# A change to a kernel

A Trainium2 kernel in Tile. Each change is traced through the code before it is run; then its result is given, and at the end why.

## The inputs

From the reference program:

~~~python
D_MODEL = 1024
BATCH = 1
SEQ = 1024
DEPTH = 2
HEAD_DIM = 64
ATTN_HEADS = 8
ATTN_KV_HEADS = 2
ATTN_GROUP = ATTN_HEADS // ATTN_KV_HEADS
WINDOW = 128
ATTN_BLOCK = 128
ROPE_THETA = 10000.0
RET_HEADS = 4
RET_DK = 64
RET_DV = 64
RET_CHUNK = 128
GLA_HEADS = 4
GLA_DK = 32
GLA_DV = 64
GLA_CHUNK = 64
GLA_GATE_RANK = 16
GLA_GATE_NORMALIZER = 16.0
EPS = 1e-6
ATTN_W = ATTN_HEADS * HEAD_DIM
RET_W = RET_HEADS * RET_DV
GLA_W = GLA_HEADS * GLA_DV
D_MIX = ATTN_W + RET_W + GLA_W
IN_SIZES = (
    ATTN_HEADS * HEAD_DIM, ATTN_KV_HEADS * HEAD_DIM, ATTN_KV_HEADS * HEAD_DIM, ATTN_W,
    RET_HEADS * RET_DK, RET_HEADS * RET_DK, RET_HEADS * RET_DV, RET_W,
    GLA_HEADS * GLA_DK, GLA_HEADS * GLA_DK, GLA_HEADS * GLA_DV, GLA_W,
    GLA_GATE_RANK,
)
D_IN = sum(IN_SIZES)
IN_SPLITS = [int(s) for s in np.cumsum(IN_SIZES)[:-1]]
kernel_name = "hymba_style_swa_retention_gla_hybrid"
_drawn_inputs = setup_inputs
def setup_inputs(seed: int = 0) -> dict:
    key = jax.random.key(seed)
    ks = jax.random.split(key, 16)
    f32 = jnp.float32
    x = jax.random.normal(ks[0], (BATCH, SEQ, D_MODEL), f32)
    c = jax.random.normal(ks[1], (BATCH, D_MODEL), f32)
    positions = jnp.broadcast_to(jnp.arange(SEQ, dtype=jnp.int32)[None, :], (BATCH, SEQ))
    w_mod = jax.random.normal(ks[2], (DEPTH, D_MODEL, 3 * D_MODEL), f32) * (0.5 * D_MODEL ** -0.5)
    b_mod = jax.random.normal(ks[3], (DEPTH, 3 * D_MODEL), f32) * 0.01
    pre_norm_gain = 1.0 + 0.02 * jax.random.normal(ks[4], (DEPTH, D_MODEL), f32)
    post_norm_gain = 1.0 + 0.02 * jax.random.normal(ks[5], (DEPTH, D_MODEL), f32)
    w_in = jax.random.normal(ks[6], (DEPTH, D_MODEL, D_IN), f32) * (D_MODEL ** -0.5)
    attn_sinks = 0.5 * jax.random.normal(ks[7], (DEPTH, ATTN_HEADS), f32)
    gla_gate_w = jax.random.normal(ks[8], (DEPTH, GLA_GATE_RANK, GLA_HEADS * GLA_DK), f32) * (GLA_GATE_RANK ** -0.5)
    gla_gate_b = 0.01 * jax.random.normal(ks[9], (DEPTH, GLA_HEADS * GLA_DK), f32)
    gla_norm_gain = 1.0 + 0.02 * jax.random.normal(ks[10], (DEPTH, GLA_DV), f32)
    w_out = jax.random.normal(ks[11], (DEPTH, D_MIX, D_MODEL), f32) * (D_MIX ** -0.5)
    return {"x": x, "c": c, "positions": positions, "w_mod": w_mod, "b_mod": b_mod,
            "pre_norm_gain": pre_norm_gain, "post_norm_gain": post_norm_gain, "w_in": w_in,
            "attn_sinks": attn_sinks, "gla_gate_w": gla_gate_w, "gla_gate_b": gla_gate_b,
            "gla_norm_gain": gla_norm_gain, "w_out": w_out}
def setup_inputs(seed=0):
    import zlib
    import numpy as np
    out = dict(_drawn_inputs(seed))
    spreads = {}
    factors = {'b_mod': 2.88,
     'pre_norm_gain': 3.588,
     'post_norm_gain': 6.445,
     'attn_sinks': 22.73,
     'gla_gate_b': 8.0,
     'gla_norm_gain': 8.0}
    for name, (base, spread) in spreads.items():
        noise = np.random.default_rng([zlib.crc32(name.encode()), seed]).standard_normal(out[name].shape)
        drawn = base * np.exp(spread * noise) if base else spread * noise
        out[name] = __import__('jax').numpy.asarray(drawn.astype(out[name].dtype))
    for name, factor in factors.items():
        out[name] = (out[name] * factor).astype(out[name].dtype)
    return out
~~~

## The kernel

This version passes the check below.

~~~python
import math
from contextlib import ExitStack
import numpy as np
import concourse.bass as bass
import concourse.tile as tile
from concourse import bass_utils, mybir
from concourse._compat import with_exitstack
F32 = mybir.dt.float32
F32R = mybir.dt.float32r
I32 = mybir.dt.int32
BF16 = mybir.dt.bfloat16
AF = mybir.ActivationFunctionType
ALU = mybir.AluOpType
AX = mybir.AxisListType
P = 128
D = 1024
S = 1024
DEPTH = 2
NT = S // P
NP_ = NT // 2
KT = D // P
EPS = 1e-6
AQ, AK, AV, AG = 0, 512, 640, 768
RQ, RK, RV, RG = 1280, 1536, 1792, 2048
GQ, GK, GV, GG, GA = 2304, 2432, 2560, 2816, 3072
D_IN = 3088
UNITS = [
    ("kv", AK), ("aq0", AQ), ("aq1", AQ + 256),
    ("gg", GG), ("rg", RG), ("gqk", GQ), ("gv", GV),
    ("rq", RQ), ("rk", RK), ("rv", RV),
    ("ag0", AG), ("ag1", AG + 256),
    ("o0", 0), ("o1", 256), ("o2", 512), ("o3", 768),
]
NU = len(UNITS)
UIDX = {n: i for i, (n, _) in enumerate(UNITS)}
LOG_CLAMP = -24.0
WIDE = ("kv", "gg", "gv", "rv", "o0")
def host_constants():
    f = np.float32
    c = {}
    c["ident"] = np.eye(P, dtype=f)
    i = np.arange(P)
    rope = np.power(f(10000.0), -np.arange(0, 64, 2, dtype=f) / f(64))
    ret = f(1.0) / np.power(f(10000.0), np.arange(32, dtype=f) / f(31))
    freq = np.concatenate([rope, ret]).astype(f)
    c["freq"] = np.broadcast_to(freq, (P, 64)).copy()
    c["causal"] = (i[:, None] <= i[None, :]).astype(f)
    c["mask2"] = ((i[:, None] <= i[None, :]) & (i[:, None] // 32 == i[None, :] // 32)).astype(f)
    c["curmask"] = (i[:, None] >= i[None, :]).astype(np.int32)
    sub = (i % 32) // 8
    c["slotmask"] = (sub[:, None] == np.arange(4)[None, :]).astype(f)
    gam = 1.0 - 2.0 ** (-5.0 - np.arange(4, dtype=np.float64))
    c["qdec"] = (gam[None, :] ** (i[:, None] + 1.0)).astype(f)
    c["kdec"] = (0.125 * gam[None, :] ** (-(i[:, None] + 1.0))).astype(f)
    cd = (gam ** 128.0)
    cdt = np.zeros((P, 2), f)
    for h in range(4):
        cdt[64 * (h % 2):64 * (h % 2) + 64, h // 2] = cd[h]
    c["cdt"] = cdt
    c["ones"] = np.ones((P, P), f)
    u = i[:, None]
    t = i[None, :]
    mats = []
    mats.append(((u >= 32 * (t // 32)) & (u <= t)).astype(f))
    for s in (1, 2, 3):
        mats.append(((u > t) & (u < 32 * s)).astype(f))
    def mid(pos, s, base):
        lo = base + 8 * s + 3
        return (u <= lo).astype(f) + 0.5 * (u == lo + 1)
    base = 32 * (t // 32)
    bcum = (u <= t).astype(f)
    mats.append((bcum - mid(t, sub[None, :], base)).astype(f))
    for s in range(4):
        m = mid(t, s, base) - bcum
        m = np.where((t % 32) < 8 * (s + 1), m, 0.0)
        mats.append(m.astype(f))
    mats.append(bcum.astype(f))
    mats.append((u > t).astype(f))
    c["tmats"] = np.stack(mats, 1)
    return c
CONSTS = host_constants()
NM = CONSTS["tmats"].shape[1]
CNAMES = list(CONSTS)
@with_exitstack
def trunk(ctx: ExitStack, tc: tile.TileContext, ins, cst, out):
    nc = tc.nc
    V, A, G, T = nc.vector, nc.scalar, nc.gpsimd, nc.tensor
    x_in, c_in, pos_in, w_mod, b_mod, pre_g, post_g, w_in, sinks, gw_in, gb_in, gn_in, w_out = [
        ins[n] for n in _INS
    ]
    cp = ctx.enter_context(tc.tile_pool(name="const", bufs=1))
    bp = ctx.enter_context(tc.tile_pool(name="big", bufs=NP_ + 2))
    gp = ctx.enter_context(tc.tile_pool(name="work", bufs=2))
    ps = ctx.enter_context(tc.tile_pool(name="psum", bufs=3, space=bass.MemoryType.PSUM))
    dr = ctx.enter_context(tc.tile_pool(name="dram", bufs=1, space=bass.MemoryType.DRAM))
    uid = [0]
    def nm(s):
        uid[0] += 1
        return f"{s}_{uid[0]}"
    def t2(dt=F32):
        return gp.tile([P, 512], dt, tag="t2", name=nm("t2"), bufs=B2)
    def t1(dt=F32):
        return gp.tile([P, 256], dt, tag="t1", name=nm("t1"), bufs=B1)
    def stage():
        return gp.tile([P, 512], F32, tag="st", name=nm("st"), bufs=BST)
    def small(w, dt=F32):
        return gp.tile([P, w], dt, tag="sm", name=nm("sm"), bufs=BS)
    def mm():
        return ps.tile([P, 512], F32, tag="mm", name=nm("mm"), bufs=MMB)
    def aux(dt=F32):
        return ps.tile([P, 512], dt, tag="aux", name=nm("aux"), bufs=8 - MMB)
    def f(ap):
        return ap.bitcast(F32)
    def h4(ap):
        return ap.rearrange("p (h q) -> p h q", h=4)
    clk = [0.0]
    jobs = []
    flags = {}
    def mult(dst, lhsT, rhs, start, stop):
        T.matmul(dst, lhsT, rhs, start=start, stop=stop)
        n = 1
        for d in rhs.shape[1:]:
            n *= d
        c = n / 2400.0
        if rhs.dtype == F32R:
            c = max(c, 0.107 if lhsT.shape[-1] > 64 else 0.055)
        else:
            c = max(4 * c, 0.21 if n > 2 else 0.03)
        clk[0] += c
    def transp(dst, src, idn):
        T.transpose(dst, src, idn)
        clk[0] += 0.056 if src.dtype == F32R else 0.109
    def job(gen):
        jobs.append([clk[0], None, gen])
    def flag(name, lat=0.0):
        flags[name] = clk[0] + lat
    def ready(j):
        need = j[1]
        if need is not None and need not in flags:
            return None
        return max(j[0], flags[need]) if need is not None else j[0]
    def step(j):
        try:
            y = next(j[2])
        except StopIteration:
            jobs.remove(j)
            return
        if isinstance(y, tuple):
            j[0], j[1] = clk[0] + y[0], y[1]
        else:
            j[0], j[1] = clk[0] + y, None
    def pump():
        moved = True
        while moved:
            moved = False
            for j in list(jobs):
                r = ready(j)
                if r is not None and r <= clk[0]:
                    step(j)
                    moved = True
                    break
    def await_flag(name):
        while name not in flags or flags[name] > clk[0]:
            pump()
            if name in flags and flags[name] <= clk[0]:
                break
            rs = [r for r in map(ready, jobs) if r is not None]
            if name in flags:
                rs.append(flags[name])
            assert rs, name
            clk[0] = max(clk[0], min(rs))
    def cload(name, dt=F32, eng=nc.sync):
        a = cst[name]
        t = cp.tile(list(a.shape), dt, name="c_" + name)
        eng.dma_start(t, a)
        return t
    c_nat = small(8)
    nc.sync.dma_start(c_nat, c_in.rearrange("o (p k) -> p (o k)", p=P))
    ident = cload("ident", eng=A)
    ones = cload("ones", eng=A)
    pos_i = gp.tile([8, P], I32, tag="row", name="posi", bufs=2)
    A.dma_start(pos_i, pos_in.rearrange("o (t p) -> (o t) p", p=P))
    freq = cload("freq", eng=A)
    c_act = cp.tile([P, 8], F32, name="c_act")
    th0 = small(8)
    A.activation(th0, c_nat, AF.Tanh, scale=0.5)
    V.scalar_tensor_tensor(c_act, th0, 1.0, c_nat, ALU.add, ALU.mult)
    V.tensor_scalar(c_act, c_act, 0.5, None, ALU.mult)
    identR = cp.tile([P, P], F32R, name="identR")
    V.tensor_copy(identR, ident)
    mhalf = cp.tile([P, 4], F32, name="mhalf")
    V.memset(mhalf, -0.5)
    xs = dr.tile([NT, P, D], F32, name="xs")
    mixS = dr.tile([NT, P, 2, KT, P], F32, name="mixS")
    aoS = dr.tile([NT, P, 4, P], F32, name="aoS")
    sgS = dr.tile([NT, P, 256], F32, name="sgS")
    srS = dr.tile([NT, P, 256], F32, name="srS")
    laS = dr.tile([NP_, P, 256], F32, name="laS")
    junk = cp.tile([P, 512], BF16, name="junk")
    modc = {}
    modg = {}
    def columns(pm, kk):
        tmp = t2()
        V.tensor_tensor(h4(tmp), h4(pm), ident.unsqueeze(1).to_broadcast((P, 4, P)), ALU.mult)
        col = small(4)
        V.tensor_reduce(col, h4(tmp), AX.X, ALU.add)
        return col
    def mod_rows(l, j, eng=nc.sync):
        rows = gp.tile([16, P], F32, tag="row", name=nm("rows"), bufs=2)
        eng.dma_start(rows[0:8, :], b_mod[l:l + 1, j * D:(j + 1) * D].rearrange("o (k p) -> (o k) p", p=P))
        eng.dma_start(rows[8:16, :], pre_g[l:l + 1, :].rearrange("o (k p) -> (o k) p", p=P))
        return rows
    def mod_rows_t(rows):
        pr = aux()
        transp(pr[:, 0:16], rows, ident[0:16, 0:16])
        rc = small(16)
        V.tensor_copy(rc, pr[:, 0:16])
        return rc
    def mod_cols(l, j, hh, pm, rc):
        res = modc[(l, j)]
        ks = slice(4 * hh, 4 * hh + 4)
        col = columns(pm, hh)
        if j == 0:
            V.tensor_tensor(res[:, ks], col, rc[:, ks], ALU.add)
        else:
            V.tensor_tensor(col, col, rc[:, ks], ALU.add)
            V.scalar_tensor_tensor(res[:, ks], col, 1.0, rc[:, 8 + 4 * hh:12 + 4 * hh], ALU.add, ALU.mult)
    def mod_tile(l, j):
        modc[(l, j)] = cp.tile([P, KT], F32, name=nm(f"mod{j}"), tag=f"mod{j}")
    def mod_first(rws, filler):
        wv = w_mod[0].rearrange("(p k) n -> p k n", k=KT)
        for j in range(2):
            mod_tile(0, j)
        rc = []
        shift, gain = modc[(0, 0)], modc[(0, 1)]
        def finish(hh, row, acc):
            pc = mm()
            for b in range(4):
                mult(pc[:, 4 + b:5 + b], acc[:, b * P:(b + 1) * P], ones[:, 0:1], True, True)
            for b in range(4):
                mult(pc[:, b:b + 1], row[0:1, b * P:(b + 1) * P], ones[0:1, 0:1], True, True)
            ks = slice(4 * hh, 4 * hh + 4)
            col = small(4)
            V.tensor_tensor(col, pc[:, 4:8], rc[1][:, ks], ALU.add)
            V.scalar_tensor_tensor(gain[:, ks], col, 1.0, rc[1][:, 8 + 4 * hh:12 + 4 * hh], ALU.add, ALU.mult)
            V.tensor_tensor(shift[:, ks], pc[:, 0:4], rc[0][:, ks], ALU.add)
            flag(("modh", 0, hh), 0.0)
        late = None
        for hh in range(2):
            wm = [bp.tile([P, KT, 512], F32, name=nm("wm"), tag="big") for _ in range(2)]
            acc = t2()
            pm = mm()
            for k in range(KT):
                if k % 2 == 0:
                    for j in range(2):
                        c0 = j * D + 512 * hh
                        nc.sync.dma_start(wm[j][:, k:k + 2, :], wv[:, k:k + 2, c0:c0 + 512])
                if k == 0:
                    V.tensor_scalar(acc, wm[1][:, k], c_act[:, k:k + 1], None, ALU.mult)
                else:
                    V.scalar_tensor_tensor(acc, wm[1][:, k], c_act[:, k:k + 1], acc, ALU.mult, ALU.add)
                mult(pm[0:1, :], c_act[:, k:k + 1], wm[0][:, k], k == 0, k == KT - 1)
                next(filler, None)
                if k == 3 and late:
                    rc.extend(mod_rows_t(r_) for r_ in rws)
                    finish(*late)
            row = gp.tile([1, 512], F32, tag="acc", name=nm("row"), bufs=1)
            A.activation(row, pm[0:1, :], AF.Copy)
            late = (hh, row, acc)
        finish(*late)
        pump()
    def mod_third(l, j):
        wv = w_mod[l].rearrange("(p k) n -> p k n", k=KT)
        if j < 2:
            mod_tile(l, j)
            rows = mod_rows(l, j)
            yield L["mod1"]
            rc = mod_rows_t(rows)
        else:
            res = cp.tile([P, D], F32, name=nm("modg"), tag="modg")
            modg[l] = res
        for hh in range(2):
            c0 = j * D + 512 * hh
            acc = gp.tile([P, 512], F32, tag="acc", name=nm("acc"), bufs=1)
            if j == 2:
                G.memset(acc, 0.0)
                nc.sync.dma_start(acc[0:1, :], b_mod[l:l + 1, c0:c0 + 512])
            for k in range(KT):
                wt = stage()
                nc.sync.dma_start(wt, wv[:, k, c0:c0 + 512])
                if k == 0 and j < 2:
                    V.tensor_scalar(acc, wt, c_act[:, k:k + 1], None, ALU.mult)
                else:
                    V.scalar_tensor_tensor(acc, wt, c_act[:, k:k + 1], acc, ALU.mult, ALU.add)
                yield L["mod2"]
            yield L["mod3"]
            pm = aux()
            mult(pm, ones, acc, True, True)
            if j < 2:
                mod_cols(l, j, hh, pm, rc)
                if j == 0:
                    flag(("modh", l, hh), L["mod4"])
            else:
                gain = stage()
                nc.sync.dma_start(gain, post_g[l:l + 1, 512 * hh:512 * hh + 512].to_broadcast((P, 512)))
                V.tensor_tensor(res[:, 512 * hh:512 * hh + 512], pm, gain, ALU.mult)
            yield L["mod5"]
        flag(("mod", l, j), L["mod6"])
    def mod_all(l, js, after=None):
        if after is not None:
            yield (0.0, after)
        for j in js:
            yield from mod_third(l, j)
    sincos = cp.tile([P, NT, 2, 64], F32, name="sincos")
    TWO_PI = 2.0 * math.pi
    def cw_consts(scale):
        rest = TWO_PI
        cs = []
        for _ in range(4):
            e = math.floor(math.log2(abs(rest))) if rest else 0
            q = 2.0 ** (e - 10)
            v = math.floor(rest / q) * q
            cs.append(v)
            rest -= v
        return [v * scale for v in cs]
    MAGIC = 1.5 * 2.0 ** 23
    posr = gp.tile([8, P], F32, tag="t1", name="posr", bufs=B1)
    V.tensor_copy(posr, pos_i)
    pposf = aux()
    transp(pposf[:, 0:8], posr, ident[0:8, 0:8])
    posf = small(8)
    V.tensor_copy(posf, pposf[:, 0:8])
    def tables():
        PIF = float(np.nextafter(np.float32(math.pi), np.float32(0)))
        ang = t2()
        V.tensor_tensor(ang.rearrange("p (t k) -> p t k", t=NT), posf.unsqueeze(2).to_broadcast((P, NT, 64)),
                        freq.unsqueeze(1).to_broadcast((P, NT, 64)), ALU.mult)
        yield
        nn = t2()
        V.tensor_scalar(nn, ang, 1.0 / (TWO_PI * 4096.0), MAGIC, ALU.mult, ALU.add)
        yield
        V.tensor_scalar(nn, nn, MAGIC, None, ALU.subtract)
        yield
        for cv in cw_consts(4096.0):
            V.scalar_tensor_tensor(ang, nn, -cv, ang, ALU.mult, ALU.add)
            yield
        for cc in range(2):
            n2 = t2()
            V.tensor_scalar(n2, ang, 1.0 / TWO_PI, 0.25 * cc, ALU.mult, ALU.add)
            yield
            V.tensor_scalar(n2, n2, MAGIC, None, ALU.add)
            yield
            V.tensor_scalar(n2, n2, MAGIC, None, ALU.subtract)
            yield
            red = t2()
            for i, cv in enumerate(cw_consts(1.0)):
                V.scalar_tensor_tensor(red, n2, -cv, red if i else ang, ALU.mult, ALU.add)
                yield
            if cc:
                V.tensor_scalar(red, red, math.pi / 2, None, ALU.add)
                yield
            V.tensor_scalar(red, red, PIF, -PIF, ALU.min, ALU.max)
            yield
            A.activation(sincos[:, :, cc, :], red.rearrange("p (t k) -> p t k", t=NT), AF.Sin)
            yield
    wtile = {}
    wnext = [0]
    def load_unit(gi):
        l, ui = divmod(gi, NU)
        name, c0 = UNITS[ui]
        src = w_out[l] if name[0] == "o" else w_in[l]
        wide = name in WIDE
        if wide:
            wt = bp.tile([P, 2, KT, 272], F32R, name=nm("ww"), tag="wide", bufs=1)
        else:
            wt = bp.tile([P, 2, KT, 256], F32R, name=nm("w"), tag="big")
        sv = src.rearrange("(k p) n -> p k n", p=P)
        for kc in range(KT // 2):
            st = stage().rearrange("p (k n) -> p k n", k=2)
            nc.sync.dma_start(st, sv[:, 2 * kc:2 * kc + 2, c0:c0 + 256])
            hi = wt[:, 0, 2 * kc:2 * kc + 2, 0:256]
            A.activation(hi, st, AF.Copy)
            E = G if kc in LO_POOL else V
            E.tensor_tensor(wt[:, 1, 2 * kc:2 * kc + 2, 0:256], st, f(hi), ALU.subtract)
        wtile[gi] = wt
        if name == "gg":
            gt = wt[:, :, :, 256:272]
            st = t1()
            sg = st[:, 0:128].rearrange("p (k n) -> p k n", k=KT)
            nc.sync.dma_start(sg, sv[:, :, GA:GA + 16])
            A.activation(gt[:, 0], sg, AF.Copy)
            V.tensor_tensor(gt[:, 1], sg, f(gt[:, 0]), ALU.subtract)
    def load_next(n=1):
        for _ in range(n):
            if wnext[0] < DEPTH * NU:
                load_unit(wnext[0])
                wnext[0] += 1
    def unit(l, name):
        return wtile[l * NU + UIDX[name]]
    PASSES = ((0, 0), (1, 0), (0, 1))
    def accum(dst, lhs_of, rhs_of):
        q = 0
        for a, b in PASSES:
            for k in range(KT):
                mult(dst, lhs_of(a, k), rhs_of(b, k), q == 0, q == 23)
                q += 1
                if q % CHUNK == 0:
                    pump()
    def project(dst, l, t, w, n=256):
        await_flag(("hT", l, t))
        c = slice((t % 2) * P, (t % 2) * P + P)
        h = hT[(l, t // 2)]
        accum(dst, lambda a, k: h[:, a, k, c], lambda b, k: w[:, b, k, 0:n])
    def rstd_of(ss, w, scale, eps):
        r = small(w)
        V.tensor_scalar(r, ss, scale, eps, ALU.mult, ALU.add)
        G.tensor_tensor(r, r, mhalf[:, :w], ALU.pow)
        return r
    def rstd2(ss):
        sst = small(1)
        V.tensor_tensor(sst, ss[:, 0:1], ss[:, 1:2], ALU.add)
        return rstd_of(sst, 1, 1.0 / D, EPS)
    hT = {}
    def pre(l, t, xt, early=False):
        p, tt = divmod(t, 2)
        if tt == 0:
            hT[(l, p)] = bp.tile([P, 2, KT, 256], F32R, name=nm("hT"), tag="big")
        h = hT[(l, p)]
        ss = small(2)
        for j in range(2):
            A.activation(junk, xt[j], AF.Square, accum_out=ss[:, j:j + 1])
        r = rstd2(ss)
        xn = [t2(), t2()] if l else xt
        for j in range(2):
            V.tensor_scalar(xn[j], xt[j], r, None, ALU.mult)
        yield L["pre1"]
        pts = {}
        def turn(j):
            pts[j] = aux()
            for k in range(4):
                transp(pts[j][:, k * P:(k + 1) * P], xn[j][:, k * P:(k + 1) * P], ident)
        if early:
            turn(0)
            turn(1)
        for j in range(2):
            yield (0.0, ("modh", l, j))
            if not early:
                turn(j)
            pt = pts[j]
            hf = t2()
            for k in range(4):
                kt = 4 * j + k
                ks = slice(k * P, (k + 1) * P)
                gain, shift = modc[(l, 1)][:, kt:kt + 1], modc[(l, 0)][:, kt:kt + 1]
                if k in TURN_ACT:
                    A.activation(hf[:, ks], pt[:, ks], AF.Identity, scale=gain, bias=shift)
                else:
                    V.tensor_scalar(hf[:, ks], pt[:, ks], gain, shift, ALU.mult, ALU.add)
            hv = hf.rearrange("p (k n) -> p k n", k=4)
            hi = h[:, 0, 4 * j:4 * j + 4, tt * P:(tt + 1) * P]
            A.activation(hi, hv, AF.Copy)
            V.tensor_tensor(h[:, 1, 4 * j:4 * j + 4, tt * P:(tt + 1) * P], hv, f(hi), ALU.subtract)
        flag(("hT", l, t), 3.0)
    def pre_first(t, early=False):
        xt = [t2(), t2()]
        for j in range(2):
            (A if early else nc.sync).dma_start(xt[j], x_in[0, t * P:(t + 1) * P, 512 * j:512 * j + 512])
        if not early:
            yield L["pf1"] + L["pf2"] * (t - 2)
        yield from pre(0, t, xt, early)
    rws = [mod_rows(0, 0, A), mod_rows(0, 1, A)]
    for t in range(2):
        job(pre_first(t, True))
    pump()
    tb = tables()
    for _ in range(7):
        next(tb)
    mod_first(rws, tb)
    for _ in tb:
        pass
    load_next()
    for t in range(2, NT):
        job(pre_first(t))
        if t == 3:
            pump()
            load_next(2)
    pump()
    causal = cload("causal")
    mask2 = cload("mask2")
    curmask = cload("curmask", I32)
    slotmask = cload("slotmask")
    qdec = cload("qdec")
    kdec = cload("kdec")
    cdt = cload("cdt")
    onesR = cp.tile([P, 2], F32R, name="onesR")
    V.tensor_copy(onesR, ones[:, 0:2])
    tmv = []
    kTr = []
    def load_tm():
        tmv.clear()
        kf = gp.tile([P, 1536], F32R, tag="k6", name=nm("k6"), bufs=1)
        for j in range(0, NM, 4):
            n = min(4, NM - j)
            st = stage()
            nc.sync.dma_start(st[:, 0:n * P], cst["tmats"][:, j:j + n, :].rearrange("p a b -> p (a b)"))
            V.tensor_copy(kf[:, j * P:(j + n) * P], st[:, 0:n * P])
            for q in range(j, j + n):
                tmv.append(kf[:, q * P:(q + 1) * P])
    def new_kT():
        kTr.clear()
        kf = gp.tile([P, 1536], F32R, tag="k6", name=nm("k6"), bufs=1)
        kTr.append(kf.rearrange("p (s v n) -> p s v n", s=3, v=4))
    gaT = [cp.tile([32, P], F32, name=f"gaT{i}") for i in range(2)]
    for g_ in gaT:
        V.memset(g_, 1.0)
    stR = cp.tile([P, 2, P], F32, name="stR")
    stG = cp.tile([P, 4, 64], F32, name="stG")
    sink8 = cp.tile([P, 2, 8], F32, name="sink8")
    nc.sync.dma_start(sink8.rearrange("p a b -> p (a b)"),
                      sinks.rearrange("(o a) b -> o (a b)", o=1).to_broadcast((P, 16)))
    V.tensor_scalar(sink8, sink8, 8.0, None, ALU.mult)
    gwt = cp.tile([32, 2, P], F32, name="gwt")
    V.memset(gwt, 0.0)
    for l in range(DEPTH):
        nc.sync.dma_start(gwt[0:16, l, :], gw_in[l])
        nc.sync.dma_start(gwt[16:17, l, :], gb_in[l:l + 1, :])
    gn5 = cp.tile([P, 2, 64], F32, name="gn5")
    nc.sync.dma_start(gn5.rearrange("p a b -> p (a b)"),
                      gn_in.rearrange("(o a) b -> o (a b)", o=1).to_broadcast((P, 128)))
    V.tensor_scalar(gn5, gn5, 0.5, None, ALU.mult)
    def rotary(dst, src, nh, t, kind):
        s4 = src.rearrange("p (h c k) -> p h c k", h=nh, c=2)
        sn = sincos[:, t, 0, kind * 32:kind * 32 + 32]
        cs = sincos[:, t, 1, kind * 32:kind * 32 + 32]
        a = t1()
        b = t1()
        a4 = a[:, 0:nh * 64].rearrange("p (h c k) -> p h c k", h=nh, c=2)
        b4 = b[:, 0:nh * 64].rearrange("p (h c k) -> p h c k", h=nh, c=2)
        V.tensor_tensor(a4, s4, cs.unsqueeze(1).unsqueeze(1).to_broadcast((P, nh, 2, 32)), ALU.mult)
        snb = sn.unsqueeze(1).to_broadcast((P, nh, 32))
        V.tensor_tensor(b4[:, :, 0, :], s4[:, :, 1, :], snb, ALU.mult)
        V.tensor_tensor(b4[:, :, 1, :], s4[:, :, 0, :], snb, ALU.mult)
        d4 = dst.rearrange("p (h c k) -> p h c k", h=nh, c=2)
        G.tensor_tensor(d4[:, :, 0, :], a4[:, :, 0, :], b4[:, :, 0, :], ALU.subtract)
        G.tensor_tensor(d4[:, :, 1, :], a4[:, :, 1, :], b4[:, :, 1, :], ALU.add)
    vtiles = {}
    def attn_kv(l, t, pk):
        kr = t1()
        rotary(kr[:, 0:128], pk[:, 0:128], 2, t, 0)
        ks = t2(F32R)[:, 0:384].rearrange("p (v c d) -> p v c d", v=2, c=3)
        krv = kr[:, 0:128].rearrange("p (v d) -> p v d", v=2)
        A.activation(ks[:, :, 0:3:2, :], krv.unsqueeze(2).to_broadcast((P, 2, 2, 64)), AF.Copy)
        V.tensor_tensor(ks[:, :, 1, :], krv, f(ks[:, :, 0, :]), ALU.subtract)
        vt = t1(F32R).rearrange("p (v a d) -> p v a d", v=2, a=2)
        pv = pk[:, 128:256].rearrange("p (v d) -> p v d", v=2)
        A.activation(vt[:, :, 0], pv, AF.Copy)
        V.tensor_tensor(vt[:, :, 1], pv, f(vt[:, :, 0]), ALU.subtract)
        vtiles[t] = vt
        yield L["kv1"]
        if t >= 3:
            for g in range(2):
                yield (0.0, ("S", l, t - 2, g))
        pt = aux(F32R)
        for v in range(2):
            for ab in range(2):
                transp(pt[:, (2 * v + ab) * P:(2 * v + ab + 1) * P],
                       ks[:, v, ab:ab + 2, :].rearrange("p a d -> p (a d)"), identR)
        V.tensor_copy(kTr[0][:, t % 3], f(pt).rearrange("p (v n) -> p v n", v=4))
        flag(("kT", l, t), L["kv2"])
    def attn_q(l, t, g, pq):
        qr = t1()
        rotary(qr, pq[:, 0:256], 4, t, 0)
        qs_ = t2(F32R)
        qs = qs_.rearrange("p (h c d) -> p h c d", h=4, c=2)
        qrv = qr.rearrange("p (h d) -> p h d", h=4)
        A.activation(qs[:, :, 0, :], qrv, AF.Copy)
        V.tensor_tensor(qs[:, :, 1, :], qrv, f(qs[:, :, 0, :]), ALU.subtract)
        yield L["aq1"]
        pt = aux(F32R)
        for h in range(4):
            transp(pt[:, h * P:(h + 1) * P], qs_[:, h * P:(h + 1) * P], identR)
        qT = t2(F32R)
        A.activation(qT, f(pt), AF.Copy)
        yield (L["aq2"], ("kT", l, t))
        sm = gp.tile([P, 4, 129], F32, tag="smx", name=nm("smx"), bufs=SMB)
        V.tensor_copy(sm[:, :, 128], sink8[:, l, 4 * g:4 * g + 4])
        if t == 0:
            G.memset(sm[:, :, 0:128], -1e30)
        for h2 in range(2):
            pss = aux()
            for hh in range(2):
                h = 2 * h2 + hh
                for ab in range(2):
                    if t == 0:
                        dst = pss[:, hh * 256:hh * 256 + 128]
                        rhs = kTr[0][:, 0, 2 * g + ab, :]
                        cur = 0
                    else:
                        s0, s1 = (t - 1) % 3, t % 3
                        lo, hi = min(s0, s1), max(s0, s1)
                        cur = 0 if s1 == lo else 1
                        dst = pss[:, hh * 256:(hh + 1) * 256]
                        rhs = kTr[0][:, lo:hi + 1:hi - lo, 2 * g + ab, :]
                    mult(dst, qT[:, h * P:(h + 1) * P], rhs, ab == 0, ab == 1)
            pv = pss.rearrange("p (h c n) -> p h c n", h=2, c=2)
            sv = sm[:, 2 * h2:2 * h2 + 2, 0:128]
            if t > 0:
                A.activation(sv, pv[:, :, 1 - cur, :], AF.Copy)
            V.copy_predicated(sv, curmask.unsqueeze(1).to_broadcast((P, 2, P)), pv[:, :, cur, :])
        mx = small(4)
        V.tensor_reduce(mx, sm, AX.X, ALU.max)
        V.tensor_scalar(mx, mx, -0.125, None, ALU.mult)
        sums = small(4)
        for h in range(4):
            A.activation(sm[:, h, :], sm[:, h, :], AF.Exp, scale=0.125, bias=mx[:, h:h + 1],
                         accum_out=sums[:, h:h + 1])
        rs = small(4)
        V.reciprocal(rs, sums)
        G.tensor_tensor(sm[:, :, 0:128], sm[:, :, 0:128], rs.unsqueeze(2).to_broadcast((P, 4, P)), ALU.mult)
        flag(("S", l, t, g))
        yield L["aq3"]
        pp = aux()
        for h in range(4):
            transp(pp[:, h * P:(h + 1) * P], sm[:, h, 0:128], ident)
        pf = [t2(F32R), t2(F32R)]
        A.activation(pf[0], pp, AF.Copy)
        V.tensor_tensor(pf[1], pp, f(pf[0]), ALU.subtract)
        parts = []
        if t > 0:
            pr = [t2(F32R), t2(F32R)]
            for a in range(2):
                G.affine_select(h4(pr[a]), h4(f(pf[a])), [[0, 4], [-1, P]], ALU.is_ge, 0.0, base=-1,
                                channel_multiplier=1)
            parts.append((vtiles[t - 1], pr))
        for a in range(2):
            G.affine_select(h4(pf[a]), h4(f(pf[a])), [[0, 4], [1, P]], ALU.is_ge, 0.0, base=0, channel_multiplier=-1)
        parts.append((vtiles[t], pf))
        yield L["aq4"]
        po = aux()
        n = 2 * len(parts)
        q = 0
        for vt, pvv in parts:
            for pa in range(2):
                mult(po, vt[:, g].rearrange("p a d -> p (a d)"), pvv[pa], q == 0, q == n - 1)
                q += 1
        ao = t1()
        pov = po.rearrange("p (k c q) -> p k c q", k=2, c=2)
        aov = ao.rearrange("p (k q) -> p k q", k=2)
        for c in range(2):
            A.activation(aov[64 * c:64 * c + 64], pov[64:128, :, c, :], AF.Copy)
            V.tensor_tensor(aov[64 * c:64 * c + 64], aov[64 * c:64 * c + 64], pov[0:64, :, c, :], ALU.add)
        nc.sync.dma_start(aoS[t, :, 2 * g:2 * g + 2, :], aov)
        flag(("ao", l, t, g), L["aq5"])
    def store_mix(t, kt0, src, n):
        mh = t1(F32R)
        ml = t1(F32R)
        mhv = mh[:, 0:n * P].rearrange("p (k q) -> p k q", k=n)
        mlv = ml[:, 0:n * P].rearrange("p (k q) -> p k q", k=n)
        A.activation(mhv, src, AF.Copy)
        V.tensor_tensor(mlv, src, f(mhv), ALU.subtract)
        nc.sync.dma_start(mixS[t, :, 0, kt0:kt0 + n, :], f(mhv))
        nc.sync.dma_start(mixS[t, :, 1, kt0:kt0 + n, :], f(mlv))
    def head_norm_gate(l, t, po, gate, scale, eps, kt0):
        sq = t1()
        A.activation(sq, po, AF.Square)
        ss = small(4)
        V.tensor_reduce(ss, h4(sq), AX.X, ALU.add)
        r = rstd_of(ss, 4, scale, eps)
        g1 = t1()
        V.tensor_tensor(h4(g1), h4(po), r.unsqueeze(2).to_broadcast((P, 4, 64)), ALU.mult)
        G.tensor_tensor(g1, g1, gate, ALU.mult)
        yield L["hn1"]
        pt = aux()
        for j in range(2):
            transp(pt[:, j * P:(j + 1) * P], g1[:, j * P:(j + 1) * P], ident)
        store_mix(t, kt0, pt[:, 0:256].rearrange("p (k q) -> p k q", k=2), 2)
        flag(("mix", l, t, kt0), L["hn2"])
    def silu2(pg):
        th = t1()
        A.activation(th, pg, AF.Tanh, scale=0.5)
        sg = t1()
        V.scalar_tensor_tensor(sg, th, 1.0, pg, ALU.add, ALU.mult)
        return sg
    def gla_logits(l, t, pg, pa, zz):
        sg = silu2(pg)
        so = t1()
        G.tensor_tensor(h4(so), h4(sg), gn5[:, l].unsqueeze(1).to_broadcast((P, 4, 64)), ALU.mult)
        nc.sync.dma_start(sgS[t], so)
        ga = small(16)
        A.activation(ga, pa, AF.Copy)
        yield L["gz1"]
        pt = aux()
        transp(pt[0:16, 0:P], ga, ident)
        A.activation(gaT[t % 2][0:16, :], pt[0:16, 0:P], AF.Copy)
        yield L["gz2"]
        pz = aux()
        mult(pz[:, 0:P], gaT[t % 2], gwt[:, l, :], True, True)
        A.activation(zz[t // 4][:, (t % 4) * P:(t % 4 + 1) * P], pz[:, 0:P], AF.Copy)
        flag(("z", l, t))
    def gla_log(l, zz):
        for t in range(NT):
            yield (0.0, ("z", l, t))
        ee = [t2(), t2()]
        for e, z in zip(ee, zz):
            A.activation(e, z, AF.Abs)
            A.activation(e, e, AF.Exp, scale=-1.0)
        for e in ee:
            A.activation(e, e, AF.Ln, bias=1.0)
        for e, z in zip(ee, zz):
            V.tensor_scalar(z, z, 0.0, None, ALU.min)
            V.tensor_tensor(z, z, e, ALU.subtract)
            V.tensor_scalar(z, z, 1.0 / 16.0, None, ALU.mult)
        for p in range(NP_):
            nc.sync.dma_start(laS[p], zz[p // 2][:, 256 * (p % 2):256 * (p % 2) + 256])
        flag(("la", l), L["gl1"])
    dec = {}
    def gla_decays(l, p):
        yield (0.0, ("la", l))
        if p > 0:
            yield (0.0, ("dec0", l, p - 1))
        la = t1()
        nc.sync.dma_start(la, laS[p])
        hl = t2(F32R)
        hc = t2(F32R)
        lc = t1()
        A.activation(hl[:, 0:256], la, AF.Copy)
        V.tensor_tensor(hl[:, 256:512], la, f(hl[:, 0:256]), ALU.subtract)
        V.tensor_scalar(lc, la, LOG_CLAMP, None, ALU.max)
        A.activation(hc[:, 0:256], lc, AF.Copy)
        V.tensor_tensor(hc[:, 256:512], lc, f(hc[:, 0:256]), ALU.subtract)
        yield L["gd1"]
        es = []
        for m0 in range(0, NM, 2):
            n = min(2, NM - m0)
            pe = aux()
            for j in range(n):
                m = m0 + j
                src = hc if 4 <= m <= 8 else hl
                for a in range(2):
                    mult(pe[:, j * 256:(j + 1) * 256], tmv[m], src[:, 256 * a:256 * a + 256], a == 0, a == 1)
            et = t2()
            A.activation(et[:, 0:n * 256], pe[:, 0:n * 256], AF.Exp)
            for j in range(n):
                es.append(et[:, j * 256:(j + 1) * 256])
            yield L["gd2"]
        eb = small(2)
        for tt in range(2):
            pb = aux()
            for a in range(2):
                mult(pb[:, 0:2], hl[:, 256 * a + P * tt:256 * a + P * tt + P], onesR, a == 0, a == 1)
            A.activation(eb[:, tt:tt + 1], pb[:, 0:1], AF.Exp)
        dec[(l, p)] = (es, eb)
        flag(("dec", l, p), L["gd3"])
    QSC = 32.0 ** -0.5
    def gla_core(l, t, qk, v):
        p, tt = divmod(t, 2)
        yield (L["gc1"], ("dec", l, p))
        es, eb = dec[(l, p)]
        if tt == 1:
            flag(("dec0", l, p))
        q, k = qk[:, 0:128], qk[:, 128:256]
        kv4 = h4(k)
        ex = [e[:, P * tt:P * tt + P] for e in es]
        s1q_, s1k_ = t2(), t2()
        G.memset(s1q_, 0.0)
        G.memset(s1k_, 0.0)
        s1q, s1k = h4(s1q_), h4(s1k_)
        qe = t1()
        V.tensor_tensor(qe[:, 0:128], q, ex[0], ALU.mult)
        V.tensor_tensor(qe[:, 128:256], q, ex[4], ALU.mult)
        qk2 = [t2(), t2()]
        q2, k2 = [a.rearrange("p (h s d) -> p h s d", h=4, s=4) for a in qk2]
        for s in range(4):
            V.tensor_scalar(q2[:, :, s, :], h4(qe[:, 128:256]), slotmask[:, s:s + 1], None, ALU.mult)
            V.tensor_tensor(k2[:, :, s, :], kv4, h4(ex[5 + s]), ALU.mult)
        for a in range(1, 4):
            V.transpose(s1q[32 * a:32 * a + 32, :, 32 * a:32 * a + 32], h4(qe[32 * a:32 * a + 32, 0:128]))
        ke = t2()
        for s in range(1, 4):
            V.tensor_tensor(ke[0:32 * s, (s - 1) * P:s * P], k[0:32 * s], ex[s][0:32 * s], ALU.mult)
            for a in range(s):
                V.transpose(s1k[32 * s:32 * s + 32, :, 32 * a:32 * a + 32],
                            h4(ke[32 * a:32 * a + 32, (s - 1) * P:s * P]))
        qb = t1()
        G.tensor_tensor(qb[:, 0:128], q, ex[9], ALU.mult)
        G.tensor_tensor(qb[:, 128:256], k, ex[10], ALU.mult)
        yield L["gc2"]
        T2 = [t2(), t2()]
        for j in range(2):
            pt = aux()
            for h in range(4):
                transp(pt[:, h * P:(h + 1) * P], qk2[j][:, h * P:(h + 1) * P], ident)
            A.activation(T2[j], pt, AF.Copy)
        if t > 0:
            pt = aux()
            transp(pt[:, 0:P], qb[:, 0:128], ident)
            A.activation(ke[:, 384:512], pt[:, 0:P], AF.Copy)
        yield L["gc3"]
        s1 = aux()
        s2 = aux()
        for h in range(4):
            mult(s2[:, h * P:(h + 1) * P], T2[1][:, h * P:(h + 1) * P], T2[0][:, h * P:(h + 1) * P], True, True)
        for h in range(4):
            mult(s1[:, h * P:(h + 1) * P], s1k[:, h, :], s1q[:, h, :], True, True)
        sc = t2()
        V.tensor_tensor(h4(sc), h4(s2), mask2.unsqueeze(1).to_broadcast((P, 4, P)), ALU.mult)
        V.tensor_tensor(sc, sc, s1, ALU.add)
        yield L["gc4"]
        if t > 0:
            yield (0.0, ("stG", l, t))
        po = aux()
        if t > 0:
            mult(po[:, 0:256], ke[:, 384:512], stG.rearrange("p h d -> p (h d)"), True, False)
        for h in range(4):
            mult(po[:, 64 * h:64 * h + 64], sc[:, h * P:(h + 1) * P], v[:, 64 * h:64 * h + 64],
                 t == 0, t == 0 or h == 3)
        if t < NT - 1:
            pst = aux()
            mult(pst[:, 0:256], qb[:, 128:256], v, True, True)
            for h in range(4):
                r = slice(32 * h, 32 * h + 32)
                V.scalar_tensor_tensor(stG[r, h, :], stG[r, h, :], eb[r, tt:tt + 1], pst[r, 64 * h:64 * h + 64],
                                       ALU.mult, ALU.add)
            flag(("stG", l, t + 1), L["gc5"])
        gate = t1()
        nc.sync.dma_start(gate, sgS[t])
        yield from head_norm_gate(l, t, po[:, 0:256], gate, 1.0 / 64.0, EPS, 6)
    def ret_rot(t, src, dec_):
        r = t1()
        rotary(r, src, 4, t, 1)
        V.tensor_tensor(h4(r), h4(r), dec_.unsqueeze(2).to_broadcast((P, 4, 64)), ALU.mult)
        return r
    def ret_core(l, t, q, k, v):
        yield L["rc1"]
        pt = aux()
        for j in range(2):
            transp(pt[:, j * P:(j + 1) * P], q[:, j * P:(j + 1) * P], ident)
            transp(pt[:, (2 + j) * P:(3 + j) * P], k[:, j * P:(j + 1) * P], ident)
        tt_ = t2()
        qT = tt_[:, 0:256]
        kTt = tt_[:, 256:512]
        A.activation(tt_, pt, AF.Copy)
        yield L["rc2"]
        sp = [aux(), aux()]
        for h in range(4):
            r = slice(64 * (h % 2), 64 * (h % 2) + 64)
            c = slice((h // 2) * P, (h // 2) * P + P)
            mult(sp[h % 2][:, c], kTt[r, c], qT[r, c], True, True)
        sc = t2()
        scv = h4(sc)
        for c in range(2):
            V.tensor_tensor(scv[:, c:4:2], sp[c][:, 0:256].rearrange("p (h q) -> p h q", h=2),
                            causal.unsqueeze(1).to_broadcast((P, 2, P)), ALU.mult)
        yield L["rc3"]
        if t > 0:
            yield (0.0, ("stR", l, t))
        po = aux()
        for j in range(2):
            if t > 0:
                mult(po[:, j * P:(j + 1) * P], qT[:, j * P:(j + 1) * P], stR[:, j, :], True, False)
            for h in (2 * j, 2 * j + 1):
                mult(po[:, 64 * h:64 * h + 64], sc[:, h * P:(h + 1) * P], v[:, 64 * h:64 * h + 64],
                     t == 0, t == 0 or h % 2 == 1)
        if t < NT - 1:
            pst = aux()
            for j in range(2):
                mult(pst[:, j * P:(j + 1) * P], k[:, j * P:(j + 1) * P], v[:, j * P:(j + 1) * P], True, True)
            for c in range(2):
                r = slice(64 * c, 64 * c + 64)
                blk = stR[r, :, 64 * c:64 * c + 64]
                V.tensor_tensor(blk, blk, pst[r, 0:256].rearrange("p (j n) -> p j n", j=2)[:, :, 64 * c:64 * c + 64],
                                ALU.add)
            V.tensor_tensor(stR, stR, cdt.unsqueeze(2).to_broadcast((P, 2, P)), ALU.mult)
            flag(("stR", l, t + 1), L["rc4"])
        sg = t1()
        nc.sync.dma_start(sg, srS[t])
        yield from head_norm_gate(l, t, po[:, 0:256], sg, 4.0 / 64.0, 4.0 * EPS, 4)
    def y_half(l, t, nh, mixt, ss, yg):
        pm = mm()
        for u in range(2):
            w = unit(l, f"o{2 * nh + u}")
            accum(pm[:, u * 256:(u + 1) * 256],
                  lambda a, k: mixt[a][k // 4][:, (k % 4) * P:(k % 4 + 1) * P], lambda b, k: w[:, b, k, 0:256])
        A.activation(junk, pm, AF.Square, accum_out=ss[:, nh:nh + 1])
        V.tensor_tensor(yg, pm, modg[l][:, 512 * nh:512 * nh + 512], ALU.mult)
    def load_mix(l, t):
        for kt0 in (0, 2, 4, 6):
            await_flag(("mix", l, t, kt0))
        mixt = [[t2(F32R), t2(F32R)], [t2(F32R), t2(F32R)]]
        for a in range(2):
            for j in range(2):
                nc.sync.dma_start(f(mixt[a][j]), mixS[t, :, a, 4 * j:4 * j + 4].rearrange("p k q -> p (k q)"))
        return mixt
    def finish(l, t, ss, yg):
        r = rstd2(ss)
        xt = [t2(), t2()]
        for j in range(2):
            sl = slice(512 * j, 512 * j + 512)
            nc.sync.dma_start(xt[j], x_in[0, t * P:(t + 1) * P, sl] if l == 0 else xs[t, :, sl])
            V.scalar_tensor_tensor(xt[j], yg[j], r, xt[j], ALU.mult, ALU.add)
            nc.sync.dma_start(out[0, t * P:(t + 1) * P, sl] if l == DEPTH - 1 else xs[t, :, sl], xt[j])
        yield L["fin1"]
        if l + 1 < DEPTH:
            yield from pre(l + 1, t, xt)
    def layer(l):
        job(mod_all(l, (2,)))
        new_kT()
        for p in range(NP_):
            last = p == NP_ - 1
            for name in ("kv", "aq0", "aq1"):
                w = unit(l, name)
                for tt in range(2):
                    t = 2 * p + tt
                    pk = mm()
                    project(pk[:, 0:256], l, t, w)
                    job(attn_kv(l, t, pk) if name == "kv" else attn_q(l, t, int(name[2]), pk))
                    pump()
                if last:
                    load_next()
        if l + 1 < DEPTH:
            job(mod_all(l + 1, (1, 0), ("mod", l, 2)))
        w = unit(l, "gg")
        zz = [t2(), t2()]
        for t in range(NT):
            pg = mm()
            project(pg[:, 0:272], l, t, w, 272)
            job(gla_logits(l, t, pg[:, 0:256], pg[:, 256:272], zz))
            pump()
        load_next()
        job(gla_log(l, zz))
        for t in range(NT):
            await_flag(("z", l, t))
        await_flag(("S", l, NT - 1, 1))
        load_tm()
        for p in range(NP_):
            job(gla_decays(l, p))
        w = unit(l, "rg")
        for t in range(NT):
            pg = mm()
            project(pg[:, 0:256], l, t, w)
            nc.sync.dma_start(srS[t], silu2(pg[:, 0:256]))
        load_next()
        G.memset(stG, 0.0)
        for p in range(NP_):
            last = p == NP_ - 1
            qks = []
            for name in ("gqk", "gv"):
                w = unit(l, name)
                for tt in range(2):
                    t = 2 * p + tt
                    pm = mm()
                    project(pm[:, 0:256], l, t, w)
                    if name == "gqk":
                        qk = t1()
                        A.activation(qk[:, 0:128], pm[:, 0:128], AF.Copy, scale=QSC)
                        A.activation(qk[:, 128:256], pm[:, 128:256], AF.Copy)
                        qks.append(qk)
                    else:
                        v = t1()
                        A.activation(v, pm[:, 0:256], AF.Copy)
                        job(gla_core(l, t, qks[tt], v))
                    pump()
                if last:
                    load_next()
        G.memset(stR, 0.0)
        for p in range(NP_):
            last = p == NP_ - 1
            rr = {}
            for name in ("rq", "rk", "rv"):
                w = unit(l, name)
                for tt in range(2):
                    t = 2 * p + tt
                    pm = mm()
                    project(pm[:, 0:256], l, t, w)
                    src = pm[:, 0:256]
                    if name == "rv":
                        v = t1()
                        A.activation(v, src, AF.Copy)
                        job(ret_core(l, t, rr[("rq", tt)], rr[("rk", tt)], v))
                    else:
                        rr[(name, tt)] = ret_rot(t, src, qdec if name == "rq" else kdec)
                    pump()
                if last:
                    load_next()
        for p in range(NP_):
            h = hT[(l, p)]
            for name in ("ag0", "ag1"):
                w = unit(l, name)
                g = int(name[2])
                pm = mm()
                for kk in range(2):
                    accum(pm[:, kk * 256:(kk + 1) * 256], lambda a, k: w[:, a, k, kk * P:(kk + 1) * P],
                          lambda b, k: h[:, b, k, :])
                for tt in range(2):
                    t = 2 * p + tt
                    await_flag(("ao", l, t, g))
                    src = pm.rearrange("p (k c q) -> p k c q", k=2, c=2)[:, :, tt, :]
                    th = t1()
                    thv = th.rearrange("p (k q) -> p k q", k=2)
                    ao = t1()
                    aov = ao.rearrange("p (k q) -> p k q", k=2)
                    nc.sync.dma_start(aov, aoS[t, :, 2 * g:2 * g + 2, :])
                    A.activation(thv, src, AF.Tanh, scale=0.5)
                    V.scalar_tensor_tensor(thv, thv, 1.0, src, ALU.add, ALU.mult)
                    V.scalar_tensor_tensor(aov, thv, 0.5, aov, ALU.mult, ALU.mult)
                    store_mix(t, 2 * g, aov, 2)
                    flag(("mix", l, t, 2 * g), L["lay1"])
                pump()
            if p < NP_ - 1:
                load_next()
        await_flag(("mod", l, 2))
        mx = {0: load_mix(l, 0)}
        for t in range(NT - 2):
            mx[t + 1] = load_mix(l, t + 1)
            ss = small(2)
            yg = [t2(), t2()]
            for nh in range(2):
                y_half(l, t, nh, mx[t], ss, yg[nh])
            job(finish(l, t, ss, yg))
            pump()
        hold = {}
        for t in range(NT - 2, NT):
            if t + 1 < NT:
                mx[t + 1] = load_mix(l, t + 1)
            hold[t] = (mx[t], small(2), [t2(), t2()])
            y_half(l, t, 0, hold[t][0], hold[t][1], hold[t][2][0])
        load_next()
        for t in range(NT - 2, NT):
            y_half(l, t, 1, hold[t][0], hold[t][1], hold[t][2][1])
            job(finish(l, t, hold[t][1], hold[t][2]))
            pump()
        if l + 1 < DEPTH:
            await_flag(("hT", l + 1, 6))
        load_next(2)
    for l in range(DEPTH):
        layer(l)
    while jobs:
        clk[0] = max(clk[0], min(r for r in map(ready, jobs) if r is not None))
        pump()
B2, B1, BS, BST, MMB, SMB = 20, 8, 16, 4, 4, 2
LO_POOL = (1, 3)
TURN_ACT = (1, 3)
L = {"pf1": 6.0, "pf2": 1.0, "mod1": 10.0, "mod2": 6.0, "mod3": 14.0, "mod4": 1.0, "mod5": 2.0, "mod6": 1.0, "pre1": 5.5, "kv1": 3.5, "kv2": 1.0, "aq1": 3.5, "aq2": 1.2, "aq3": 7.0, "aq4": 4.5, "aq5": 4.0, "hn1": 6.0, "hn2": 4.0, "gz1": 1.0, "gz2": 1.0, "gl1": 10.0, "gd1": 5.5, "gd2": 0.3, "gd3": 1.5, "gc1": 0.5, "gc2": 4.0, "gc3": 2.5, "gc4": 2.0, "gc5": 1.5, "rc1": 3.5, "rc2": 1.2, "rc3": 1.5, "rc4": 1.5, "fin1": 4.0, "lay1": 6.0}
CHUNK = 6
_INS = ["x", "c", "positions", "w_mod", "b_mod", "pre_norm_gain", "post_norm_gain", "w_in", "attn_sinks",
        "gla_gate_w", "gla_gate_b", "gla_norm_gain", "w_out"]
def kernel(**inputs):
    import concourse.bacc as _bacc
    nc = _bacc.Bacc("TRN2", target_bir_lowering=False, num_devices=1)
    arrays, ins, cst = {}, {}, {}
    for name in _INS:
        a = np.ascontiguousarray(inputs[name])
        arrays[f"in_{name}_dram"] = a
        ins[name] = nc.dram_tensor(f"in_{name}_dram", a.shape, mybir.dt.from_np(a.dtype), kind="ExternalInput").ap()
    for name in CNAMES:
        a = np.ascontiguousarray(CONSTS[name])
        arrays[f"cst_{name}_dram"] = a
        cst[name] = nc.dram_tensor(f"cst_{name}_dram", a.shape, mybir.dt.from_np(a.dtype), kind="ExternalInput").ap()
    out = nc.dram_tensor("out_0_dram", (1, S, D), F32, kind="ExternalOutput").ap()
    with tile.TileContext(nc) as tc:
        with tc.manual_schedule(engines={mybir.EngineType.PE}):
            trunk(tc, ins, cst, out)
    r = bass_utils.run_bass_kernel_spmd(nc, [arrays], core_ids=[0])
    return r.results[0]["out_0_dram"]
~~~

## The check

Each version is built for the chip and then run in the instruction-level simulator with its race detector on. The run must end, and the outputs must be finite and agree with the reference within bounds. A version can fail by a data race, a semaphore race, a deadlock, NaN or inf, wrong values, a read of memory that it has not written, or a refusal by the build. The simulator fills memory that was never written with NaN and refuses most reads of bytes that still belong to an earlier tile. Tile gives a tile its slot at its first write; tiles of one tag take their slots in the order in which the code first writes them, while other ready work may be reordered; a deadlock over slots is found when the kernel is built.

## Change 1, to the kernel above

~~~diff
--- before.py
+++ after.py
@@ -210,8 +210,8 @@
         eng.dma_start(rows[0:8, :], b_mod[l:l + 1, j * D:(j + 1) * D].rearrange("o (k p) -> (o k) p", p=P))
         eng.dma_start(rows[8:16, :], pre_g[l:l + 1, :].rearrange("o (k p) -> (o k) p", p=P))
         return rows
-    def mod_rows_t(rows):
-        pr = aux()
+    def mod_rows_t(rows, pool=aux):
+        pr = pool()
         transp(pr[:, 0:16], rows, ident[0:16, 0:16])
         rc = small(16)
         V.tensor_copy(rc, pr[:, 0:16])
@@ -236,9 +236,9 @@
         def finish(hh, row, acc):
             pc = mm()
             for b in range(4):
+                mult(pc[:, b:b + 1], row[0:1, b * P:(b + 1) * P], ones[0:1, 0:1], True, True)
+            for b in range(4):
                 mult(pc[:, 4 + b:5 + b], acc[:, b * P:(b + 1) * P], ones[:, 0:1], True, True)
-            for b in range(4):
-                mult(pc[:, b:b + 1], row[0:1, b * P:(b + 1) * P], ones[0:1, 0:1], True, True)
             ks = slice(4 * hh, 4 * hh + 4)
             col = small(4)
             V.tensor_tensor(col, pc[:, 4:8], rc[1][:, ks], ALU.add)
@@ -260,9 +260,12 @@
                 else:
                     V.scalar_tensor_tensor(acc, wm[1][:, k], c_act[:, k:k + 1], acc, ALU.mult, ALU.add)
                 mult(pm[0:1, :], c_act[:, k:k + 1], wm[0][:, k], k == 0, k == KT - 1)
-                next(filler, None)
+                if not hh:
+                    next(filler, None)
+                    next(filler, None)
                 if k == 3 and late:
-                    rc.extend(mod_rows_t(r_) for r_ in rws)
+                    pump()
+                    rc.extend(mod_rows_t(r_, mm) for r_ in rws)
                     finish(*late)
             row = gp.tile([1, 512], F32, tag="acc", name=nm("row"), bufs=1)
             A.activation(row, pm[0:1, :], AF.Copy)
@@ -473,7 +476,7 @@
         job(pre_first(t, True))
     pump()
     tb = tables()
-    for _ in range(7):
+    for _ in range(9):
         next(tb)
     mod_first(rws, tb)
     for _ in tb:
~~~

### Trace

**Step 1. The diff, hunk by hunk.**
- `mod_rows_t(rows, pool=aux)`: the row transposes may go to another PSUM tag.
- `finish`: the `row` matmuls into `pc[:, 0:4]` now precede the `acc` matmuls into `pc[:, 4:8]`.
- `mod_first` loop: two `next(filler, None)` per trip for `hh == 0` only. At `hh == 1, k == 3` a `pump()` is added, and the two row transposes take `mm` tiles.
- `tables()` is advanced 9 times before `mod_first`, not 7.

**Step 2. Does `pump()` at `hh == 1, k == 3` step any job?**
Two jobs exist: `pre_first(0, True)` and `pre_first(1, True)`. The first pump ran them to `yield L["pre1"]`. The clock held 0.109 from the `pposf` transpose, so both are due at 5.609.

Each `mult(pm[0:1, :], ...)` is fp32 with n = 512 and adds 4 × 512/2400 = 0.853. After 8 trips of `hh = 0` and 4 of `hh = 1` the clock is near 10.35, so both jobs step. Each runs `turn(0)` and `turn(1)` and stops at `yield (0.0, ("modh", l, j))` with j = 0. That flag is set only in `finish`, which has not run, so `ready` returns None and the pump ends.

At that point no code has read `modc` or written `hT`.

**Step 3. Aux slots.**
`aux` has 8 − 4 = 4 slots. The first writes in order are `pposf`, then four `pts` tiles (two per job). The fifth reuses the slot of `pposf`, whose only reader is `V.tensor_copy(posf, pposf[:, 0:8])`, long issued and independent of the PE work that follows.

All four slots then stay held until the jobs resume after `("modh", 0, 0)` and `("modh", 0, 1)`. Does any PE instruction before that need an aux slot? The row transposes would, since PE order is fixed and `finish` needs their `rc`; that would be a cycle. They are called as `mod_rows_t(r_, mm)`, so they do not. `finish` uses `pc = mm()`, and the remaining `hh = 1` trips write `pm`. The final pump's early jobs skip `turn`. No aux request falls inside the holding interval.

**Step 4. The mm tag, four slots.**
The first writes in PE order are:
1. `pm` of hh 0, slot 0.
2. `pm` of hh 1, slot 1.
3. `pr` of `rws[0]`, slot 2.
4. `pr` of `rws[1]`, slot 3.
5. `pc` of the first `finish`, which needs a free slot.
6. `pc` of the second `finish`.

For the fifth, slot 0 frees after `A.activation(row, pm[0:1, :], AF.Copy)` of hh 0. That needs only the eight matmuls already ahead on PE and the single `acc` tag slot, of which this `row` is the first user. The slots of `pr` also free after `V.tensor_copy(rc, ...)`. Neither depends on a later PE instruction.

For the sixth, both `pr` slots are free by their copies. The second `row` waits for the first `finish` to read the first `row`; those matmuls are earlier on PE. There is no cycle.

**Step 5. An open accumulation group.**
The pumped transposes and `pc` matmuls now fall between k = 3 and k = 4 of the `pm` group of hh 1. Could a `start=True` there clear its written bits? The Trainium skill's PSUM page limits the clearing to the 2 KiB bank of the output and the quadrants written. Every `mm` and `aux` tile in use here is [P, 512] fp32, exactly 2048 bytes, one bank each, and `pm` is still live. Its bank is untouched, so trips 4 to 7 add as intended.

**Step 6. Swapped matmuls in `finish`.**
All eight write single columns of one bank with start and stop True. Does a later `start=True` lose earlier columns? The same page states that bits are cleared and bytes not written keep their data; no column receives a second, accumulating matmul. Both `V` reads of `pc` come after all eight and depend on them. `row[0:1, 128b:128b+128]` and `ones[0:1, 0:1]` contract over one partition, as before. The column mapping (0–3 shift, 4–7 gain) is unchanged.

**Step 7. Filler count.**
Yields of `tables()`: `ang` 1, `nn` 2, four reductions, 7 in all. For `cc = 0`: 3 for `n2`, 4 for `red`, clamp, Sin, giving 9. For `cc = 1`: one more for the π/2 add, giving 10. The total is 26.

Nine advances before `mod_first` end after the MAGIC add of `cc = 0`; bare `next(tb)` cannot raise there. Sixteen in `hh = 0` bring 25, ending at the clamp of `cc = 1`. The last, the second Sin, runs in `for _ in tb: pass`. All of `sincos` is written before any `rotary` call.

**Step 8. Other tags under the new order.**
`t2` has 20 slots: four `xt`, `ang`, `nn`, two `n2`, two `red` and two `acc` make 12 before any `hf`. `sm` has 16: `c_nat`, `th0`, `posf`, six from the two early `pre` calls, two `rc`, two `col`, making 13. In `row` (2 slots), the second `rows` takes the slot of `pos_i`, freed by the `posr` copy. `big` has 6: four `wm`, and `hT[(0, 0)]` is still first written in the final pump. No wrap blocks.

**Step 9. Operands.**
The fp32 transpose of [16, P] goes into `pr[:, 0:16]` of an fp32 `mm` tile; VectorE reads it at base partition 0. The earlier `turn` transposes read `xn`, scaled in place by VectorE before the jobs' first yield, and `ident`, already loaded. Every source has a writer ahead of it.

**Step 10. Later interleaving.**
The clock total at the end of `mod_first`, C, is the same sum. In the old pump job 0 set its `hT` flag before job 1's transposes; now both flags fall at C + 3.0, about 0.87 later for t = 0. The first `project` starts that much later, which can shift where jobs land on PE. Data gating is by flags and by Tile's own dependencies; apart from the early tiles of step 3, the `aux` tiles have their readers issued in the same job step that writes them. A small shift changes order, and no hold pattern is added. A full listing of the later order was not formed.

**Step 11. Weighing.**
No fault was found. The riskiest new access is the early filling of all four `aux` banks before `modh` exists; it is closed by `rc.extend(mod_rows_t(r_, mm) for r_ in rws)`, which keeps the row transposes out of that tag. The residue of doubt is the shifted PE order of step 10. The forecast is a pass.

Verdict before the run: it passes the check (chance of passing: 93 in 100).

### Result

The version passed the check.

## Why change 1 passed

A near version deadlocked:

~~~text
DeadlockException: Deadlock detected!
Tile aux_39_238 (needed by I-239, InstMatmult from kernel.py::131) is waiting for a slot of tag 'aux' of pool 'psum' (bufs=4); all of that tag's slots are held by aux_35_218, aux_36_223, aux_37_228, aux_38_233.
Tile st_67_358 (needed by I-359, InstDMACopy from kernel.py::383) is waiting for a slot of tag 'st' of pool 'work' (bufs=4); all of that tag's slots are held by st_62_341, st_63_345, st_64_349, st_65_353.
Tile smx_188_983 (needed by I-985, InstMemset from kernel.py::591) is waiting for a slot of tag 'smx' of pool 'work' (bufs=2); all of that tag's slots are held by smx_152_797, smx_171_911.
[cut]
~~~

From that version to this one:

~~~diff
--- before.py
+++ after.py
@@ -211,6 +211,6 @@
         eng.dma_start(rows[8:16, :], pre_g[l:l + 1, :].rearrange("o (k p) -> (o k) p", p=P))
         return rows
-    def mod_rows_t(rows):
-        pr = aux()
+    def mod_rows_t(rows, pool=aux):
+        pr = pool()
         transp(pr[:, 0:16], rows, ident[0:16, 0:16])
         rc = small(16)
@@ -266,5 +266,5 @@
                 if k == 3 and late:
                     pump()
-                    rc.extend(mod_rows_t(r_) for r_ in rws)
+                    rc.extend(mod_rows_t(r_, mm) for r_ in rws)
                     finish(*late)
             row = gp.tile([1, 512], F32, tag="acc", name=nm("row"), bufs=1)
~~~

The easiest place to break is the `pump()` at `k == 3` of the second half. By then both early jobs are due, so each runs `turn(0)` and `turn(1)`: four `aux` tiles, which is all `8 - MMB` slots. Their readers stand after `yield (0.0, ("modh", l, j))` and use layer 0's `modc`, which only `finish` writes. Nothing frees an `aux` slot before the matmuls of `finish` have run.

The line that keeps this right is `rc.extend(mod_rows_t(r_, mm) for r_ in rws)`. It takes the two row transposes from `mm`, where the first half's `pm` and both `pr` tiles free themselves through reads that need no later PE instruction.

In the near version the same call used `aux`. Its message names `aux_39_238`, needed by I-239, with all four slots held by `aux_35_218` to `aux_38_233`. Counted through the `nm` calls in code order, these are the first row transpose and the four `pts` tiles. PE order is fixed by `manual_schedule`, so the `finish` matmuls stood behind I-239 and the holders could not drain. The `st` and `smx` waits are likely consequences.

The original kernel also used `aux` there, but had no `pump()` at that place: the `pts` tiles were filled only after the last `finish`. The deciding rule comes from the code and the message: a slot is freed after the last access to its tile, here by its readers, and these readers lay behind the request.

The trace in hindsight. The forecast was right. Step 3 decided it: it counted four slots against four `pts` tiles, named the row transposes as the request that would close a cycle, and closed the matter with `mod_rows_t(r_, mm)`. The near version's message bears this out. Step 4 then showed that `mm` brings no cycle of its own. Recounted: clock 0.109 + 12 × 0.853, near 10.35, against 5.609; 26 filler yields; 12 `t2` tiles of 20 and 13 `sm` tiles of 16. Step 10 left the later PE order unformed; the build and the simulator pass settle that doubt for this version. No run on a chip is shown.

To carry over. When jobs are pumped earlier, count the slots their tiles hold until a later event, and check that every in-order PE instruction needed to produce that event takes its tiles from another tag or from slots that free without it.
